# A change to a kernel

A Trainium2 kernel in raw Bass. Each change is traced through the code before it is run; then its result is given, and at the end why.

## The inputs

From the reference program:

~~~python
D_MODEL = 1024
BATCH = 1
SEQ = 256
DEPTH = 2
HEAD_DIM = 64
BLOCK_Q = 128
ROPE_THETA = 10000.0
LN_EPS = 1e-5
N_SB_HEADS = D_MODEL // (2 * HEAD_DIM)
N_DSA_HEADS = D_MODEL // (2 * HEAD_DIM)
N_IDX_HEADS = 4
IDX_DIM = 64
DSA_TOPK_MAX = 256
N_DIFF_HEADS = D_MODEL // (2 * HEAD_DIM)
DIFF_DIM = HEAD_DIM
D_FF = ((-(-8 * D_MODEL // 3)) + 255) // 256 * 256
SB_W = N_SB_HEADS * HEAD_DIM
DSA_W = N_DSA_HEADS * HEAD_DIM
EVEN_SPLITS = (SB_W, SB_W, SB_W, DSA_W, HEAD_DIM, HEAD_DIM, N_IDX_HEADS * IDX_DIM, IDX_DIM, N_IDX_HEADS)
EVEN_IN = sum(EVEN_SPLITS)
EVEN_OUT = SB_W + DSA_W
DIFF_W = N_DIFF_HEADS * 2 * DIFF_DIM
N_EVEN = (DEPTH + 1) // 2
N_ODD = DEPTH // 2
ALPHA = (2 * DEPTH) ** 0.25
BETA = (8 * DEPTH) ** -0.25
F32 = jnp.float32
DEPTH_2 = 1
N_META = 16
HGRN_HEADS = 8
HGRN_EXPAND = 128
HGRN_FDIM = HGRN_HEADS * HGRN_EXPAND
HGRN_VDIM = D_MODEL
HGRN_HEAD_V = HGRN_VDIM // HGRN_HEADS
CONV_DIM = D_MODEL
CONV_WIDTH = 3
D_FF_2 = 2816
FFN_CONV_WIDTH = 3
def setup_inputs(seed=0):
    out = dict(first_inputs(seed))
    for name, value in second_inputs(seed + 1).items():
        if name != "x":
            out[name + "_2"] = value
    return out
def setup_inputs(seed=0):
    import zlib
    import numpy as np
    out = dict(_drawn_inputs(seed))
    spreads = {}
    factors = {'lam_q1': 187.456,
     'lam_k1': 36.576,
     'lam_q2': 8.0,
     'lam_k2': 8.0,
     'subln_g': 8.0,
     'lb_param_2': 8.0,
     'attn_norm_w_2': 2.86,
     'hgrn_norm_w_2': 31.603,
     'ffn_norm_w_2': 13.736,
     'ffn_conv_b_2': 20.764,
     'final_norm_w_2': 21.499}
    for name, (base, spread) in spreads.items():
        noise = np.random.default_rng([zlib.crc32(name.encode()), seed]).standard_normal(out[name].shape)
        drawn = base * np.exp(spread * noise) if base else spread * noise
        out[name] = jnp.asarray(drawn.astype(out[name].dtype))
    for name, factor in factors.items():
        out[name] = (out[name] * factor).astype(out[name].dtype)
    return out
~~~

## The kernel

This version passes the check below. Parts that the changes do not touch are left out, as marked.

~~~python
import math
from contextlib import ExitStack
import numpy as np
import concourse.bass as bass
from concourse import mybir
F32 = mybir.dt.float32
F32R = mybir.dt.float32r
I32 = mybir.dt.int32
ALU = mybir.AluOpType
ACT = mybir.ActivationFunctionType
P = 128
D = 1024
KT = D // P
T1 = 256
META = 16
T2 = META + T1
FF = 2816
FT = FF // P
UNIT = 1024
RAW = 8
SPLIT = 4
LEAD = 3
DEPTH = 2
# ... lines 24 to 31 left out
LEVELS = (64, 32, 16, 8, 4, 2, 1)
ROUND = 1.5 * 2.0 ** 23
SEGMENTS = [
# ... lines 35 to 61 left out
START, SPLIT_UNITS = starts()
MOD_UNITS = SEGMENTS[0][1]
LATE_UNITS = 8
SECTIONS = 6 * DEPTH
SIDE = SECTIONS - 3
# ... lines 67 to 129 left out
def build(nc, weights, side_weights, xT, metaT, vecs, consts, positions, out):
    with ExitStack() as ctx:
        def sb(name, shape, dt=F32, on=ctx):
            return on.enter_context(nc.sbuf_tensor(name, shape, dt))
        def sem(name):
            return ctx.enter_context(nc.semaphore(name))
        raw = sb("raw", [P, RAW, UNIT])
        whi = sb("whi", [P, SPLIT, UNIT], F32R)
        wlo = sb("wlo", [P, SPLIT, UNIT], F32R)
        x = sb("x", [P, KT, T2])
        xa = sb("xa", [P, KT, T1])
        cst = sb("cst", [P, NCST])
        vec = sb("vec", [P, NVEC])
        mods = sb("mods", [P, 2 * 6 * KT])
        small = sb("small", [P, 96])
        affine = sb("affine", [P, 3, 4, KT])
# ... lines 146 to 154 stand in the diff
        meta_pairs = sb("meta_pairs", [META, HEADS, META])
        with ExitStack() as ffn:
            hhi = sb("hhi", [P, KT, T2], F32R, ffn)
            hlo = sb("hlo", [P, KT, T2], F32R, ffn)
            ahi = sb("ahi", [P, FT, T2], F32R, ffn)
            alo = sb("alo", [P, FT, T2], F32R, ffn)
        free_hhi = sb("free_hhi", [P, KT * T2])
        free_hlo = sb("free_hlo", [P, KT * T2])
# ... lines 163 to 180 stand in the diff
        def rec_tok(n):
            return side_conv[0:META, 0:D] if n == 0 else free_hhi[:, D * (n - 1):D * n]
        def state(n):
            return free_hlo[:, D * n:D * n + D]
# ... lines 185 to 188 left out
        load_done = [sem(f"load_done{n}") for n in range(RAW // 2)]
        acc_free = [sem(f"acc_free{n}") for n in range(4)]
        names = """hi_ready lo_ready units_done small_loaded cst_loaded x_loaded pos_loaded act_step dve_step pool_step
            csilu_ready first_used side_loaded0 side_loaded1 side_done side_used mods_done mods_ready affine_ready xa_ready x_norm h_f32 hhi_ready h_ready angles_ready trig_ready
            mean_ready d_ready sq_ready var_ready std_ready vt_mm vt_read rope_mm rope_done
# ... lines 194 to 200 left out
        S = {n: sem(n) for n in names}
        (hi_ready, lo_ready, units_done, small_loaded, cst_loaded, x_loaded, pos_loaded, act_step, dve_step, pool_step,
         csilu_ready, first_used, side_loaded0, side_loaded1, side_done, side_used, mods_done, mods_ready, affine_ready, xa_ready, x_norm, h_f32, hhi_ready, h_ready, angles_ready, trig_ready,
         mean_ready, d_ready, sq_ready, var_ready, std_ready, vt_mm, vt_read, rope_mm, rope_done,
# ... lines 205 to 218 left out
        def lin(i, m, per=8):
            return m if i is None else i * per + m
# ... lines 221 to 226 left out
            def wait(self, back=0):
                self.eng.wait_ge(self.s, lin(self.i, self.n - back, self.per))
        def each(eng, n, fn, head=0, tail=0, steps=None, per=0):
# ... lines 230 to 233 left out
            if rounds:
                first = steps.n if steps else 0
# ... lines 236 to 247 left out
        def unit_loaded(eng, i, m):
            c = (m + MOD_UNITS + (LATE_UNITS if m >= SEG["even"] else 0)) // RAW + 1
            eng.wait_ge(load_done[((m + MOD_UNITS) % RAW) // 2], lin(i, 16 * c, 16))
# ... lines 251 to 265 left out
        SEG = {name: n for name, n, _ in SEGMENTS}
# ... lines 267 to 270 left out
        def _(sp):
            sp.dma_start(vec[:, :], vecs).then_inc(small_loaded, 16)
            sp.dma_start(pos[:, :], positions.partition_broadcast(P)).then_inc(pos_loaded, 16)
            slots = RAW // 2
            def load(s, chunk):
                sp.dma_start(raw[:, 2 * s:2 * s + 2, :].rearrange("p a b -> p (a b)"), weights[chunk])\
                    .then_inc(load_done[s], 16)
# ... lines 278 to 283 left out
            for name, n, kind in SEGMENTS:
                first, split0, _ = START[name]
                chunks = min(n // 2, CHUNKS - slots - first // 2)
                def follow(i, j):
                    if kind == "mod":
                        sp.wait_ge(first_used, lin(i, (MOD_UNITS if name == "late" else 0) + 2 * j + 2))
                    else:
                        sp.wait_ge(lo_ready, lin(i, split0 + 2 * j + 2))
                    load((first // 2 + j) % slots, lin(i, first // 2 + j + slots, slots))
# ... lines 293 to 306 left out
        def _(act):
            st = Steps(act, act_step)
            A = nc.scalar.activation
            def split(i, m):
# ... lines 311 to 313 left out
                A(whi[:, m % SPLIT, :], raw[:, (m + MOD_UNITS) % RAW, :], ACT.Copy).then_inc(hi_ready, 1)
            def prime(seg):
                for m in range(LEAD):
                    split(None, START[seg][1] + m)
# ... lines 318 to 324 stand in the diff
            def copy_hi(H, t):
                for n in range(KT):
                    act.wait_ge(h_f32, 8 * H + n + 1)
                    A(hhi[:, n, 0:t], tile[:, n % 4, 0:t], ACT.Copy).then_inc(hhi_ready, 1)
            def norm(L, t, eps, deviations=True):
                view = x[:, :, T2 - t:T2]
                nc.scalar.preload_act_table_set("natural_log_exp_and_others")
                for half in range(2):
# ... lines 333 to 336 left out
                    elif L == 5:
                        for n in range(4 * half, 4 * half + 4):
                            acc_read(act, None, START["out2"][2] + n)
# ... lines 340 to 343 left out
                    sq = big[:, 0, 4 * half * t:4 * half * t + 4 * t].rearrange("p (k t) -> p k t", k=4)
# ... lines 345 to 362 left out
            act.wait_ge(small_loaded, 32)
            A(small[:, 0:KT], V("c", 0, KT), ACT.Silu).then_inc(csilu_ready, 1)
            act.wait_ge(angles_ready, 1)
            A(trig[:, 0, :], tile[:, 2, 0:T1], ACT.Sin).then_inc(trig_ready, 1)
# ... lines 367 to 374 stand in the diff
                    unit_done(act, i, m0 + j)
                    A(qkv[:, mine(i, j), 0:T1], acc[(a0 + j) % 4][:, 0:T1], ACT.Copy)\
                        .then_inc(acc_free[(a0 + j) % 4], 1)
                segment(seg, unit)
            to_qkv("even")
# ... lines 380 to 390 left out
            for h in range(HEADS):
# ... lines 392 to 394 left out
                e = lev[:, 0, 384 * (h % 2):384 * (h % 2) + 384]
# ... lines 396 to 400 left out
                if h >= 1:
                    stick_weights(h - 1)
                if h >= 3 and h % 2 == 1:
# ... lines 404 to 409 stand in the diff
                    act.wait_ge(idx_mm, 2 * qt + n + 1)
                    A(big[:, qt, 2 * n * w:2 * n * w + 2 * w], acc[2 * qt + n][:, 0:2 * w], ACT.Relu,
                      scale=0.125).then_inc(relu_done, 1)
            def softmax(t0, turns, comps, after):
                for t in range(turns + 3 * comps):
                    if t < turns:
                        w = P * ((t // comps) % 2 + 1)
                        act.wait_ge(s_masked, t0 + t + 1)
                        s = lev[:, 1, 256 * (t % 8):256 * (t % 8) + w]
                        A(s, s, ACT.Exp, bias=small[:, 16 + t % 8:17 + t % 8], scale=-1.0,
                          accum_out=small[:, 24 + t % 8:25 + t % 8]).then_inc(p_exp, 1)
                    g, r = divmod(t - 3 * comps + 1, comps)
                    if g >= 0 and r == 0 and g < 16:
# ... lines 423 to 428 left out
                        A(lev[:, 2, half], turned[g % 2][:, 0:w], ACT.Copy).then_inc(pt_ready, 1)
# ... lines 430 to 438 left out
            def ffn_tiles(seg, f, t):
                _, m0, a0 = START[seg]
# ... lines 441 to 444 left out
                def unit(i, j):
                    k = j // 2
                    if j % 2 == 0:
                        unit_done(act, i, m0 + j)
                        if k >= 2:
                            acc_read(act, i, a0 + j - 3)
                        A(side[:, k % 2, 0:t], acc[(a0 + j) % 4][:, 0:t], ACT.Silu)\
# ... lines 452 to 454 left out
                segment(seg, unit, head=4)
# ... lines 456 to 466 left out
            A(small[:, 52:54], aux[3][:, 0:2], ACT.Exp).then_inc(lam_exp, 1)
# ... lines 468 to 471 left out
            def diff_square(h):
                act.wait_ge(o_copied, h + 1)
                A(big[:, 1, 256 * h:256 * h + 256], big[:, 0, 256 * h:256 * h + 256], ACT.Square).then_inc(o_sq, 1)
# ... lines 475 to 479 left out
            for n in range(6):
# ... lines 481 to 487 left out
                if n >= 2:
                    k = n - 2
                    act.wait_ge(on_f32, k + 1)
                    A(hhi[:, 2 * k:2 * k + 2, 0:T1],
                      big[:, 0, 512 * k:512 * k + 512].rearrange("p (k t) -> p k t", k=2), ACT.Copy).then_inc(o_hi, 1)
# ... lines 493 to 501 left out
            def conv_unit(i, j):
# ... lines 503 to 506 left out
                if r == 0:
                    if k >= 2:
                        acc_read(act, i, a0c + j - 7)
                    A(side[:, k % 2, :], bank[:, 0:T2], ACT.Copy).then_inc(acc_free[(a0c + j) % 4], 1)
# ... lines 511 to 516 left out
            def gate_unit(i, j):
                k, r = divmod(j, 2)
                unit_done(act, i, m0g + j)
                if r == 0:
                    if k >= 2:
                        act.wait_ge(conv_out, 8 + k - 1)
                    A(side[:, k % 2, :], acc[(a0g + j) % 4][:, 0:T2], ACT.Sigmoid).then_inc(sig_ready, 1)
# ... lines 524 to 533 left out
            def qfv_unit(i, j):
                unit_done(act, i, m0q + j)
                b = (a0q + j) % 4
                if j < 8:
# ... lines 538 to 541 left out
                    A(side[:, j % 2, :], acc[b][:, 0:T2], ACT.Sigmoid).then_inc(sig_ready, 1)
# ... lines 543 to 546 left out
                else:
                    A(big[:, 2, (j - 16) * T2:(j - 15) * T2], acc[b][:, 0:T2], ACT.Copy).then_inc(acc_free[b], 1)
# ... lines 549 to 568 left out
            A(small[:, 80:88], G[:, :, META + P - 1], ACT.Exp).then_inc(last_exp, 1)
            for n in range(4):
                act.wait_ge(kd_mm, n + 1)
                rows = META if n < 2 else P
                A(lev[0:rows, 1, 512 * n:512 * n + 512], aux[n][0:rows, :], ACT.Copy).then_inc(kd_read, 1)
# ... lines 574 to 576 left out
            for h in range(HEADS):
                act.wait_ge(out_mm, h + 1)
                A(lev[:, 0, T2 * h:T2 * h + T2], acc[h % 4][:, 0:T2], ACT.Square).then_inc(head_sq, 1)
            for h in range(HEADS + 2):
                if h < HEADS:
# ... lines 582 to 584 left out
                    st(A(side[:, h % 2, :], aux[h % 2][:, 0:T2], ACT.Ln, bias=RMS_EPS))
                if 1 <= h <= HEADS:
                    st.wait(1 if h < HEADS else 0)
                    A(side[:, (h - 1) % 2, :], side[:, (h - 1) % 2, :], ACT.Exp, scale=-0.5).then_inc(head_std, 1)
# ... lines 589 to 591 left out
            segment("out2", lambda i, j: None)
            norm(5, T2, RMS_EPS, False)
            copy_hi(5, T2)
            _, m0f, a0f = START["ffn2"]
            def silu(i, k):
# ... lines 597 to 599 left out
                A(side[:, k % 2, :], conv[:, k % 2, :], ACT.Silu).then_inc(gate_act, 1)
# ... lines 601 to 615 left out
            segment("ffn2", ffn2_unit, head=4)
            high(None, FT - 2)
            high(None, FT - 1)
            segment("down2", lambda i, j: None)
            norm(6, T1, RMS_EPS, False)
        @block.vector
        def _(dve):
            st = Steps(dve, dve_step)
            v = nc.vector
            def split(i, m):
                dve.wait_ge(hi_ready, lin(i, m + 1))
                v.tensor_tensor(wlo[:, m % SPLIT, :], raw[:, (m + MOD_UNITS) % RAW, :], whi[:, m % SPLIT, :].bitcast(F32),
                                ALU.subtract).then_inc(lo_ready, 1)
            def prime(seg):
                for m in range(LEAD):
                    split(None, START[seg][1] + m)
# ... lines 632 to 638 stand in the diff
                    fn(i, j)
                each(dve, SEG[seg], unit, max(head, 4 if m0 == 0 else 0), LEAD if seg in ("even", "down2") else 0, steps, per)
            def low(dst, src, high):
                return v.tensor_tensor(dst, src, high.bitcast(F32), ALU.subtract)
            def add_mods(group, sections, parts):
                dve.wait_ge(mods_done, sections)
                for n, (a, b, one) in enumerate(parts):
                    bias = V("b_mod", a, b - a)
                    ins = v.scalar_tensor_tensor(mods[:, a:b], aux[3][:, a:b], float(one), bias, ALU.add, ALU.add)
                    if n == len(parts) - 1:
                        ins.then_inc(mods_ready, 1)
                dve.wait_ge(mods_ready, group)
# ... lines 651 to 660 left out
            MODULATION = {0: (0, 0), 1: (0, 3), 2: (1, 0), 3: (1, 3)}
            def modulate(H, n):
                layer, s = MODULATION[H]
                v.tensor_scalar(tile[:, n % 4, 0:T1], x[:, n, META:T2], M(layer, s + 1, n), M(layer, s, n),
                                ALU.mult, ALU.add).then_inc(h_f32, 1)
# ... lines 666 to 671 left out
            def prepare_affine(L):
                layer, s_ = MODULATION[L + 1]
                scale, shift = M(layer, s_ + 1, 0, 8), M(layer, s_, 0, 8)
# ... lines 675 to 677 left out
                v.tensor_tensor(affine[:, L, 1, :], affine[:, L, 1, :], shift, ALU.add).then_inc(affine_ready, 1)
# ... lines 679 to 707 left out
            st(v.tensor_scalar(turns, ang, 1.0 / (2 * math.pi), ROUND, ALU.mult, ALU.add))
            st.wait()
            st(v.tensor_scalar(turns, turns, -ROUND, None, ALU.add))
            for part in TWO_PI:
                st.wait()
                st(v.scalar_tensor_tensor(ang, turns, -part, ang, ALU.mult, ALU.add))
# ... lines 714 to 719 left out
            v.tensor_scalar(tile[:, 2, 0:T1], tile[:, 2, 0:T1], -1.0, math.pi / 2, ALU.mult, ALU.add)\
                .then_inc(angles_ready, 1)
            st(v.tensor_tensor(small[:, 72:80], V("lb", 0, KT), V("lb", KT, KT), ALU.max))
            st.wait()
            v.tensor_tensor(small[:, 56:64], V("lb", 0, KT), small[:, 72:80], ALU.subtract)
            v.tensor_tensor(small[:, 64:72], V("lb", KT, KT), small[:, 72:80], ALU.subtract).then_inc(lb_diff, 1)
            dve.wait_ge(lb_exp, 1)
            st(v.tensor_tensor(small[:, 72:80], small[:, 56:64], small[:, 64:72], ALU.add))
            st.wait()
            st(v.reciprocal(small[:, 72:80], small[:, 72:80]))
            st.wait()
            st(v.tensor_tensor(small[:, 56:64], small[:, 56:64], small[:, 72:80], ALU.mult))
            st.wait()
            st(v.tensor_scalar(small[:, 64:72], small[:, 56:64], -1.0, 1.0, ALU.mult, ALU.add))
            st(v.tensor_scalar(small[:, 48:49], V("subln_g"), 1.0 - LAMBDA_INIT, None, ALU.mult))
# ... lines 735 to 738 left out
            st(v.memset(mod_sums[0], 0.0))
            st(v.memset(mod_sums[1], 0.0))
            dve.wait_ge(csilu_ready, 1)
            st.wait()
            for u in range(MOD_UNITS):
                if u % 2 == 0:
                    dve.wait_ge(load_done[(u % RAW) // 2], 16 * (u // RAW + 1))
                if u >= 1:
                    dve.wait_ge(first_used, u)
# ... lines 748 to 773 stand in the diff
                    t_ = qkv[:, tr, 0:T1]
                    src = acc[r_ % 4][:, 256:512] if doubled else t_
                    a, b = big[:, 2, 512 * (r_ % 2):512 * (r_ % 2) + 256], big[:, 2, 512 * (r_ % 2) + 256:512 * (r_ % 2) + 512]
                    st(v.tensor_tensor(a, src, trig[:, 0, :], ALU.mult))
                    st(v.tensor_tensor(b, acc[r_ % 4][:, 0:256], trig[:, 1, :], ALU.mult))
# ... lines 779 to 784 stand in the diff
                    dve.wait_ge(sb_mm, h - 1)
                v.scalar_tensor_tensor(stick_w[h % 2], acc[h % 3][:, 0:384], 0.0,
                                       C("past_neg", 384), ALU.min, ALU.add).then_inc(xmin_done, 1)
            def out_low(g, n):
                dve.wait_ge(o_hi, g + 1)
                low(hlo[:, g, 0:T1], aux[n % 2][:, 0:T1], hhi[:, g, 0:T1]).then_inc(o_done, 1)
            for h in range(HEADS):
                dve.wait_ge(abs_done, h + 1)
                if h >= 2:
                    dve.wait_ge(tri_done, h - 1)
                s_ = side_conv[:, 384 * (h % 2):384 * (h % 2) + 384]
# ... lines 796 to 801 stand in the diff
                st.wait()
                v.tensor_tensor(s_, s_, C("past", 384), ALU.mult).then_inc(sp_ready, 1)
                if h >= 3 and h % 2 == 1:
# ... lines 805 to 810 stand in the diff
                st(v.tensor_scalar(small[:, 32 + 4 * qt:36 + 4 * qt], wi, 0.5, None, ALU.mult))
            st.wait()
            for n in range(4):
                for qt in range(2):
                    w = P * (qt + 1)
                    dve.wait_ge(relu_done, 2 * qt + n % 2 + 1)
                    sc = lev[:, 0, 256 * qt:256 * qt + w]
                    at_ = (2 * (n % 2) + n // 2) * w
                    rl = big[:, qt, at_:at_ + w]
                    wi = small[:, 32 + 4 * qt + n:33 + 4 * qt + n]
                    if n == 0:
                        st(v.tensor_scalar(sc, rl, wi, None, ALU.mult))
                    else:
                        st.wait(1)
                        st(v.scalar_tensor_tensor(sc, rl, wi, sc, ALU.mult, ALU.add))
            scores = [lev[:, 0, 256 * qt:256 * qt + P * (qt + 1)] for qt in range(2)]
            masks = [C("causal", P * (qt + 1), at=P * (1 - qt)) for qt in range(2)]
            for qt in range(2):
                st.wait(1)
                st(v.tensor_tensor(scores[qt], scores[qt], masks[qt], ALU.add))
            for n in range(TOPK // 8):
                for qt in range(2):
                    st.wait(1)
                    st(v.max(small[:, 40:48] if qt == 0 else small[:, 80:88], scores[qt]))
                for qt in range(2):
                    st.wait(1)
                    best = small[:, 40:48] if qt == 0 else small[:, 80:88]
# ... lines 838 to 841 left out
            for qt in range(2):
                st.wait(1)
                st(v.tensor_tensor(scores[qt], scores[qt], masks[qt], ALU.add))
            st.wait()
            def softmax(t0, turns, comps, mask, after):
                def scale(t):
                    dve.wait_ge(p_exp, t0 + t + 1)
                    inv = small[:, 32 + t % 8:33 + t % 8]
                    st(v.reciprocal(inv, small[:, 24 + t % 8:25 + t % 8]))
                    st.wait()
                    w = P * ((t // comps) % 2 + 1)
                    s = lev[:, 1, 256 * (t % 8):256 * (t % 8) + w]
# ... lines 854 to 857 left out
                    else:
                        st(v.tensor_tensor(inv, inv, small[:, 54:55], ALU.mult))
                        st.wait()
                        first = lev[:, 1, 256 * ((t - 1) % 8):256 * ((t - 1) % 8) + w]
                        v.scalar_tensor_tensor(first, s, inv, first, ALU.mult, ALU.add).then_inc(p_ready, 1)
                base = 0 if comps == 1 else 16
                for t in range(turns + 3 * comps + 1):
                    if t < turns:
# ... lines 866 to 869 left out
                        v.tensor_tensor_reduce(lev[:, 1, 256 * (t % 8):256 * (t % 8) + w], acc[t % 3][:, 0:w],
                                               mask((t // comps) % 2), -0.125, 3e38, ALU.add, ALU.min,
                                               small[:, 16 + t % 8:17 + t % 8]).then_inc(s_masked, 1)
# ... lines 873 to 875 left out
            dve.wait_ge(side_done, 3)
# ... lines 877 to 882 left out
            def residual_wide(seg, L, gate):
                _, m0, a0 = START[seg]
                def unit(i, j):
                    unit_done(dve, i, m0 + j)
                    bank = acc[(a0 + j) % 4]
                    if gate is not None:
                        v.scalar_tensor_tensor(x[:, j, META:T2], bank[:, 0:T1], M(*gate, j), xa[:, j, :],
                                               ALU.mult, ALU.add).then_inc(acc_free[(a0 + j) % 4], 1)
# ... lines 891 to 896 left out
            def residual_deep(seg, L, gate, base):
# ... lines 898 to 901 left out
                for n in range(KT):
# ... lines 903 to 907 left out
                    if gate is not None:
                        v.scalar_tensor_tensor(x[:, n, META:T2], bank[:, 0:T1], M(*gate, n), xa[:, n, :],
                                               ALU.mult, ALU.add).then_inc(y_read, 1)
                    else:
                        v.tensor_tensor(x[:, n, META:T2], bank[:, META:T2], x[:, n, META:T2], ALU.add)\
                            .then_inc(y_read, 1)
            def ffn_tiles(seg, f):
                _, m0, a0 = START[seg]
# ... lines 916 to 919 left out
                def unit(i, j):
# ... lines 921 to 924 left out
                    else:
                        unit_done(dve, i, m0 + j)
# ... lines 927 to 929 left out
                        v.tensor_tensor(tile[:, k % 4, 0:T1], side[:, k % 2, 0:T1], acc[(a0 + j) % 4][:, 0:T1],
                                        ALU.mult).then_inc(acc_free[(a0 + j) % 4], 1)
                segment(seg, unit, head=4)
                low_part(None, FT - 2)
                low_part(None, FT - 1)
            add_mods(2, 6, [(16, 24, 1), (24, 32, 0), (32, 48, 1)])
            prepare_affine(0)
            residual_wide("out0", 0, (0, 2))
            normalize(0)
            ffn_tiles("ffn0", 0)
            add_mods(3, 8, [(48, 56, 0), (56, 64, 1)])
# ... lines 941 to 943 left out
            def rope_tile(i, j):
                t = j - 3
                if i is None and not 0 <= t < 16:
# ... lines 947 to 949 left out
                a, b = (big[:, 2, 512 * (t % 2) + c:512 * (t % 2) + c + 256] for c in (0, 256))
                st(v.tensor_tensor(a, t_, trig[:, 0, :], ALU.mult))
                st(v.tensor_tensor(b, aux[t % 4][:, 0:256], trig[:, 1, :], ALU.mult))
# ... lines 953 to 959 stand in the diff
            dve.wait_ge(lam_exp, 1)
            st(v.tensor_tensor(small[:, 54:55], small[:, 53:54], small[:, 52:53], ALU.subtract))
            st.wait()
            st(v.tensor_scalar(small[:, 54:55], small[:, 54:55], -LAMBDA_INIT, None, ALU.add))
            st.wait()
            def diff_copy(h):
                dve.wait_ge(pv_mm, 16 + 2 * h + 2)
                v.tensor_copy(big[:, 0, 256 * h:256 * h + 256], aux[h % 2][:, 0:T1]).then_inc(o_copied, 1)
            def diff_out(t):
                h, r = divmod(t - 9, 4)
                if r == 0 and 0 <= h < 7:
                    diff_copy(h)
            softmax(16, 32, 2, lambda qt: masks[qt], diff_out)
            diff_copy(7)
            for n in range(4):
                part = slice(512 * n, 512 * n + 512)
                dve.wait_ge(ms_std, n + 1)
                v.scalar_tensor_tensor(big[:, 0, part], big[:, 0, part], small[:, 48:49], big[:, 2, part],
                                       ALU.mult, ALU.mult).then_inc(on_f32, 1)
            for n in range(4):
                dve.wait_ge(o_hi, 8 + n + 1)
                low(hlo[:, 2 * n:2 * n + 2, 0:T1], big[:, 0, 512 * n:512 * n + 512].rearrange("p (k t) -> p k t", k=2),
# ... lines 982 to 987 stand in the diff
            def rms(L, H, w):
                dve.wait_ge(std_ready, L + 1)
                h_tiles(H, T2, lambda n: v.scalar_tensor_tensor(
                    tile[:, n % 4, :], x[:, n, :], V(w, n), rstd[:, :], ALU.mult, ALU.mult).then_inc(h_f32, 1))
            rms(4, 4, "attn_w")
            _, m0c, a0c = START["conv"]
            YB, GA, VT = (big[:, n, :].rearrange("p (k t) -> p k t", k=KT) for n in range(3))
            Q, K, G = (qkv[:, 8 * n:8 * n + 8, :] for n in range(3))
            def convolve(src, dst, w, bias):
                if bias is None:
                    st(v.tensor_scalar(dst, src[:, 2:2 + T2], w(2), None, ALU.mult))
                else:
                    st(v.tensor_scalar(dst, src[:, 2:2 + T2], w(2), bias, ALU.mult, ALU.add))
                st.wait()
                st(v.scalar_tensor_tensor(dst, src[:, 1:1 + T2], w(1), dst, ALU.mult, ALU.add))
                st.wait()
                return v.scalar_tensor_tensor(dst, src[:, 0:T2], w(0), dst, ALU.mult, ALU.add)
            def conv_unit(i, j):
# ... lines 1006 to 1009 left out
                if r == 1:
                    unit_done(dve, i, m0c + j)
                    acc_read(dve, i, a0c + j - 1)
                    v.tensor_tensor(padded[:, k % 2, 2:2 + T2], side[:, k % 2, :], bank[:, 0:T2], ALU.mult)\
# ... lines 1014 to 1016 left out
                    st(convolve(padded[:, k % 2, :], conv[:, k % 2, :],
                                lambda tap: vec[:, at(kk, wcol + KT * tap)], None))
                if r == 2:
                    unit_done(dve, i, m0c + j)
                    st.wait()
                    v.tensor_tensor(conv[:, k % 2, :], conv[:, k % 2, :], bank[:, 0:T2], ALU.mult)\
                        .then_inc(acc_free[b], 1)
                if r == 3:
                    acc_read(dve, i, a0c + j - 1)
                    acc_read(dve, i, a0c + j)
                    v.tensor_tensor(YB[:, kk, :], conv[:, k % 2, :], tile[:, k % 2, :], ALU.mult)\
                        .then_inc(conv_out, 1)
            dve.wait_ge(pads_ready, 1)
            segment("conv", conv_unit, head=8, steps=st, per=6)
            _, m0g, a0g = START["gates"]
# ... lines 1032 to 1046 left out
            def distances(n):
                b = LEVELS[n]
                g, m = level_blocks(n, G), level_blocks(n, level_tiles(n))
                first, second, end = (Ellipsis, slice(0, b)), (Ellipsis, slice(b, 2 * b)), (Ellipsis, slice(b - 1, b))
# ... lines 1051 to 1054 left out
            def qfv_unit(i, j):
                b = (a0q + j) % 4
                if j < 8:
                    unit_done(dve, i, m0q + j)
                    dve.wait_ge(sig_ready, 8 + j + 1)
                    v.tensor_tensor(Q[:, j, :], side[:, j % 2, :], acc[b][:, 0:T2], ALU.mult).then_inc(acc_free[b], 1)
                elif j < 16:
                    k = j - 8
                    acc_read(dve, i, a0q + j)
                    v.tensor_scalar(G[:, k, :], tile[:, j % 2, :], small[:, 64 + k:65 + k], small[:, 56 + k:57 + k],
                                    ALU.mult, ALU.add).then_inc(f_ready, 1)
                    dve.wait_ge(f_ready, k + 1)
                    v.tensor_scalar(K[:, k, :], G[:, k, :], -1.0, 1.0, ALU.mult, ALU.add).then_inc(k_ready, 1)
# ... lines 1068 to 1143 left out
            for h in range(HEADS + 3):
                if h < HEADS:
# ... lines 1146 to 1148 left out
                    v.tensor_tensor(conv[:, h % 2, :], VT[:, h, :], side[:, h % 2, :], ALU.mult).then_inc(head_scaled, 1)
# ... lines 1150 to 1197 left out
        def _(pe):
# ... lines 1199 to 1204 left out
            def wide(seg, t, ready=None, before=0, tiles=1, ahead=None, head=1):
                _, m0, a0 = START[seg]
# ... lines 1207 to 1220 left out
            def deep(seg, f, t):
                _, m0, a_end = START[seg]
# ... lines 1223 to 1236 left out
            def mod_section(s_):
                if s_ < 3:
                    pe.wait_ge(first_used, KT * (s_ + 1))
                else:
                    pe.wait_ge(side_done, s_ - 2)
                for k in range(KT):
                    q = KT * s_ + k
                    ins = mm(aux[3][:, q:q + 1], mod_sums[s_][:, P * k:P * k + P], C("ones", 1), start=True, stop=True)
                ins.then_inc(mods_done, 1)
            def stats(L, t, between=None, deviations=True):
                view = x[:, :, T2 - t:T2]
                if deviations:
                    for n in range(KT):
                        if L in NORM_WIDE:
                            acc_read(pe, None, START[NORM_WIDE[L]][2] + n)
                        else:
                            pe.wait_ge(y_read, 8 * NORM_DEEP[L] + n + 1)
                        ins = mm(aux[0][:, 0:t], C("mean"), view[:, n, :], start=n == 0, stop=n == KT - 1)
                    ins.then_inc(mean_ready, 1)
                if between:
                    between()
                for half in range(2):
                    pe.wait_ge(sq_ready, 2 * L + half + 1)
                    for n in range(4 * half, 4 * half + 4):
                        ins = mm(aux[1][:, 0:t], C("mean"), big[:, 0, n * t:n * t + t], start=n == 0, stop=n == KT - 1)
                ins.then_inc(var_ready, 1)
# ... lines 1263 to 1278 left out
            def rope(items, base):
                for r, (tr, doubled) in enumerate(items):
                    if r >= 4:
                        pe.wait_ge(rope_done, base + r - 3)
# ... lines 1283 to 1298 left out
            def suffix_sums(h):
                pe.wait_ge(sp_ready, h + 1)
                s_ = side_conv[:, 384 * (h % 2):384 * (h % 2) + 384]
                o = acc[h % 3]
                mm(o[:, 0:T1], C("tri"), s_[:, 0:T1], start=False, stop=False, skip_group_check=True)
                mm(o[:, P:T1], C("neg8"), s_[:, T1:384], start=False, stop=False, skip_group_check=True)
                mm(o[:, T1:384], C("tri"), s_[:, T1:384], start=False, stop=True, skip_group_check=True)\
# ... lines 1306 to 1314 left out
                mm(o[:, P:T1], even_tok(1)[:, 64 * h:64 * h + 64], w[:, T1:384], start=False, stop=True,
                   skip_group_check=True).then_inc(sb_mm, 1)
            pe.wait_ge(rope_done, 8)
            pe.wait_ge(vt_read, 3)
# ... lines 1319 to 1326 stand in the diff
                if h >= 1:
                    stick_sum(h - 1)
            stick_sum(HEADS - 1)
            pe.wait_ge(xmin_done, 8)
# ... lines 1331 to 1338 left out
            def softmax(t0, turns, comps, q_k, values, out_bank):
# ... lines 1340 to 1347 left out
                def turn(g):
# ... lines 1349 to 1352 left out
                    for s_ in range(g % 2 + 1):
                        ins = nc.tensor.transpose(turned[g % 2][:, P * s_:P * s_ + P],
                                                  lev[:, 1, 256 * (t % 8) + P * s_:256 * (t % 8) + P * s_ + P], C("ident"))
                    ins.then_inc(tp_mm, 1)
                def weigh(g):
# ... lines 1358 to 1360 left out
                    for s_ in range(n):
                        ins = mm(o, values(g, s_), lev[:, 2, 256 * (g % 2) + P * s_:256 * (g % 2) + P * s_ + P],
                                 start=s_ == 0, stop=s_ == n - 1)
# ... lines 1364 to 1376 left out
                return qkv[p0:p0 + 64, 12 + h // 2, :], qkv[p0:p0 + 64, 16, :]
            def sparse_out(g):
                h, qt = divmod(g, 2)
                if qt == 0 and h % 2 == 0:
# ... lines 1381 to 1386 stand in the diff
            wide("out0", T1, o_done)
            stats(0, T1)
            wide("ffn0", T1, h_ready, 8)
            mod_section(6)
            mod_section(7)
            pe.wait_ge(mods_ready, 3)
            deep("down0", 0, T1)
            stats(1, T1)
            def turn_tile(i, j):
                t = j - 2
                if i is None and not 0 <= t < 16:
                    return
                acc_read(pe, i, START["odd"][2] + t)
                pe.wait_ge(rope_done, lin(i, 8 + t - 3))
# ... lines 1401 to 1407 stand in the diff
            mm(aux[3][:, 0:2], C("ones", rows=64), small[0:64, 50:52], start=True, stop=True).then_inc(lam_sum, 1)
            for a in range(START["odd"][2] + 20, START["odd"][2] + 24):
                acc_read(pe, None, a)
# ... lines 1411 to 1423 left out
            softmax(16, 32, 2, diff_qk, lambda g, s_: diff_tok(s_)[:, P * (g // 2):P * (g // 2) + P], diff_out)
            pe.wait_ge(s_masked, 48)
            for n in range(4):
                pe.wait_ge(o_sq, 2 * n + 2)
# ... lines 1428 to 1434 stand in the diff
            stats(4, T2, None, False)
            wide("conv", T2, h_ready, 32)
            wide("gates", T2)
            wide("qfv", T2)
            VT = big[:, 2, :].rearrange("p (k t) -> p k t", k=KT)
            a0q = START["qfv"][2]
# ... lines 1441 to 1530 left out
        def _(pool):
# ... lines 1532 to 1535 left out
            def sum_section(e, last_chunk):
                total = mod_sums[3 + e]
                for k in range(KT):
# ... lines 1539 to 1549 left out
                    else:
                        ins.then_inc(side_done, 1)
                    if k % 2 == 1 and chunk + 2 <= last_chunk:
                        if k < KT - 1:
                            used.wait()
                        else:
                            pool.wait_ge(side_done, e + 1)
# ... lines 1557 to 1563 left out
            pool.wait_ge(first_used, MOD_UNITS - 2)
# ... lines 1565 to 1569 left out
            nc.gpsimd.tensor_scalar(xa[:, :, :], x[:, :, META:T2], ALPHA, 0.0, ALU.mult, ALU.add).then_inc(xa_ready, 1)
            pool.wait_ge(o_done, 8)
            pool.wait_ge(side_done, 3)
# ... lines 1573 to 1579 left out
            pool.wait_ge(side_done, 6)
# ... lines 1581 to 1590 left out
            for n in range(len(LEVELS)):
                pool.wait_ge(decay_ready, n + 1)
                m, k_ = level_blocks(n, level_tiles(n)), level_blocks(n, qkv[:, 8:16, :])
                first = (Ellipsis, slice(0, LEVELS[n]))
                nc.gpsimd.tensor_tensor(m[first], m[first], k_[first], ALU.mult).then_inc(level_k, 1)
# ... lines 1596 to 1605 left out
def kernel(**inputs):
# ... lines 1607 to 1612 left out
    even = np.concatenate([w_even, np.zeros((D, 20 * P - w_even.shape[1]), np.float32)], 1)
# ... lines 1614 to 1661 left out
~~~

## The check

Each version is built for the chip and then run in the instruction-level simulator with its race detector on. The run must end, and the outputs must be finite and agree with the reference within bounds. A version can fail by a data race, a semaphore race, a deadlock, NaN or inf, wrong values, a read of memory that it has not written, or a refusal by the build. The simulator fills memory that was never written with NaN and refuses most reads of bytes that still belong to an earlier tile.

## Change 1, to the kernel above

~~~diff
--- before.py
+++ after.py
@@ -146,9 +146,9 @@
         pos = sb("pos", [P, T1], I32)
         trig = sb("trig", [P, 2, T1])
         tile = sb("tile", [P, 4, T2])
-        pairs_of = sb("side_conv", [P, 4, T2])
-        side = pairs_of[:, 0:2, :]
-        conv = pairs_of[:, 2:4, :]
+        beside = sb("side_conv", [P, 4, T2])
+        side = beside[:, 0:2, :]
+        conv = beside[:, 2:4, :]
         padded = sb("padded", [P, 2, 2 + T2])
         std = sb("std", [P, T2])
         rstd = sb("rstd", [P, T2])
@@ -163,18 +163,18 @@
         qkv = sb("qkv", [P, 24, T2])
         big = sb("big", [P, 3, KT * T2])
         lev = sb("lev", [P, 3, KT * T2])
+        side_conv = beside[:, :, :].rearrange("p k t -> p (k t)")
         def flat4(a):
             return qkv[:, a:a + 4, :].rearrange("p k t -> p (k t)")[:, 0:D]
         mod_sums = [
             flat4(0), flat4(4),
-            big[:, 0, 0:D], big[:, 1, 0:D], flat4(20), lev[:, 0, 1088:1088 + D],
+            big[:, 2, 0:D], big[:, 1, 0:D], flat4(20), lev[:, 0, 1088:1088 + D],
             lev[:, 0, 0:D], lev[:, 0, 1088:1088 + D],
-            big[:, 2, 1088:1088 + D], lev[:, 0, 0:D], lev[:, 0, 1088:1088 + D], big[:, 1, 0:D],
+            big[:, 2, 1088:1088 + D], lev[:, 0, 0:D], lev[:, 0, 1088:1088 + D], side_conv[:, 0:D],
         ]
         mod_ring = [lev[:, 1, 0:2 * D], lev[:, 2, 0:2 * D]]
         def even_tok(n):
             return big[:, n, 1088:1600]
-        side_conv = pairs_of[:, :, :].rearrange("p k t -> p (k t)")
         stick_w = [big[:, n, 1600:1984] for n in range(2)]
         def diff_tok(n):
             return free_hlo[:, D * n:D * n + D]
@@ -318,7 +318,7 @@
             def segment(seg, fn, head=0, steps=None, per=0):
                 m0 = START[seg][1]
                 def unit(i, j):
-                    if i is not None or m0 + j + LEAD < SPLIT_UNITS:
+                    if i is not None or m0 + j + LEAD < (SEG["even"] if seg == "even" else SPLIT_UNITS):
                         split(i, m0 + j + LEAD)
                     fn(i, j)
                 each(act, SEG[seg], unit, max(head, 4 if m0 == 0 else 0), LEAD if seg in ("even", "down2") else 0, steps, per)
@@ -367,8 +367,8 @@
             A(trig[:, 1, :], tile[:, 3, 0:T1], ACT.Sin).then_inc(trig_ready, 1)
             act.wait_ge(lb_diff, 1)
             A(small[:, 56:72], small[:, 56:72], ACT.Exp).then_inc(lb_exp, 1)
+            prime("even")
             copy_hi(0, T1)
-            prime("even")
             def to_qkv(seg):
                 _, m0, a0 = START[seg]
                 def unit(i, j):
@@ -404,6 +404,7 @@
                     stick_out(h // 2 - 1)
             stick_weights(HEADS - 1)
             stick_out(3)
+            prime("out0")
             for qt in range(2):
                 w = P * (qt + 1)
                 for n in range(2):
@@ -632,7 +633,7 @@
             def segment(seg, fn, head=0, steps=None, per=0):
                 m0 = START[seg][1]
                 def unit(i, j):
-                    if i is not None or m0 + j + LEAD < SPLIT_UNITS:
+                    if i is not None or m0 + j + LEAD < (SEG["even"] if seg == "even" else SPLIT_UNITS):
                         if m0 + j + LEAD >= SPLIT:
                             dve.wait_ge(units_done, lin(i, m0 + j + LEAD - SPLIT + 1))
                         split(i, m0 + j + LEAD)
@@ -748,26 +749,21 @@
                 total = mod_sums[u // KT]
                 v.scalar_tensor_tensor(total, raw[:, u % RAW, :], small[:, u % KT:u % KT + 1], total,
                                        ALU.mult, ALU.add).then_inc(first_used, 1)
+            prime("even")
             add_mods(1, 2, [(0, 8, 0), (8, 16, 1)])
             dve.wait_ge(x_loaded, 32)
             dve.wait_ge(trig_ready, 2)
             h_tiles(0, T1, lambda n: modulate(0, n))
-            prime("even")
             nothing = lambda i, j: None
-            def late_sum(i, j):
-                if i is None and j == SEG["even"] - LEAD - 1:
-                    first = START["late"][0]
-                    st(v.memset(mod_sums[2], 0.0))
-                    st.wait()
-                    for k in range(KT):
-                        u = first + k
-                        if k % 2 == 0:
-                            dve.wait_ge(load_done[(u % RAW) // 2], 16 * (u // RAW + 1))
-                        if k >= 1:
-                            dve.wait_ge(first_used, MOD_UNITS + k)
-                        v.scalar_tensor_tensor(mod_sums[2], raw[:, u % RAW, :], small[:, k:k + 1], mod_sums[2],
-                                               ALU.mult, ALU.add).then_inc(first_used, 1)
-            segment("even", late_sum)
+            def late_sum(k):
+                u = START["late"][0] + k
+                if k % 2 == 0:
+                    dve.wait_ge(load_done[(u % RAW) // 2], 16 * (u // RAW + 1))
+                if k >= 1:
+                    dve.wait_ge(first_used, MOD_UNITS + k)
+                v.scalar_tensor_tensor(mod_sums[2], raw[:, u % RAW, :], small[:, k:k + 1], mod_sums[2],
+                                       ALU.mult, ALU.add).then_inc(first_used, 1)
+            segment("even", nothing)
             def rope(items, base):
                 for r_, (tr, doubled) in enumerate(items):
                     dve.wait_ge(rope_mm, base + r_ + 1)
@@ -779,6 +775,8 @@
                     st.wait()
                     v.tensor_tensor(t_, a, b, ALU.add).then_inc(rope_done, 1)
             rope(EVEN_ROPE, 0)
+            dve.wait_ge(rope_done, 8)
+            st(v.memset(mod_sums[2], 0.0))
             def stick_exponents(h):
                 dve.wait_ge(tri_done, h + 1)
                 if h >= 2:
@@ -796,6 +794,7 @@
                 st(v.tensor_scalar(s_, acc[h % 3][:, 0:384], 0.125, 0.0, ALU.mult, ALU.max))
                 if h >= 1:
                     stick_exponents(h - 1)
+                late_sum(h)
                 dve.wait_ge(soft_done, h + 1)
                 st.wait()
                 st(v.tensor_tensor(s_, s_, lev[:, 0, 384 * (h % 2):384 * (h % 2) + 384], ALU.add))
@@ -805,6 +804,7 @@
                     out_low(h // 2 - 1, h // 2 - 1)
             stick_exponents(HEADS - 1)
             out_low(3, 3)
+            prime("out0")
             dve.wait_ge(vt_read, 3)
             for qt in range(2):
                 wi = even_tok(2)[:, 256 + 128 * qt + 64:256 + 128 * qt + 68]
@@ -953,7 +953,7 @@
                 st.wait()
                 v.tensor_tensor(t_, a, b, ALU.add).then_inc(rope_done, 1)
             segment("odd", rope_tile, head=3, steps=st, per=16)
-            add_mods(4, 12, [(64, 72, 1), (72, 80, 0), (80, 96, 1)])
+            add_mods(4, 11, [(64, 72, 1), (72, 80, 0), (80, 88, 1)])
             prepare_affine(2)
             v.tensor_tensor(small[0:64, 50:52], vec[0:64, VEC["lam"]:VEC["lam"] + 4:2],
                             vec[0:64, VEC["lam"] + 1:VEC["lam"] + 4:2], ALU.mult).then_inc(lam_prod, 1)
@@ -982,6 +982,7 @@
                     hhi[:, 2 * n:2 * n + 2, 0:T1]).then_inc(o_done, 1)
             residual_wide("out1", 2, (1, 2))
             normalize(2)
+            add_mods(5, 12, [(88, 96, 1)])
             ffn_tiles("ffn1", 1)
             residual_deep("down1", 3, (1, 5), 1)
             normalize(3, last=True)
@@ -1319,8 +1320,8 @@
             logits(0)
             logits(1)
             for h in range(HEADS):
-                if h in (3, 5, 7):
-                    mod_section(2 + (h - 3) // 2)
+                if h in (4, 6):
+                    mod_section(1 + h // 2)
                 suffix_sums(h)
                 if h + 2 < HEADS:
                     logits(h + 2)
@@ -1381,6 +1382,7 @@
                     pe.wait_ge(o_done, 4 + h // 2 - 1)
                 p0 = 64 * (h % 2)
                 return aux[(h // 2) % 2][p0:p0 + 64, P * qt:P * qt + P]
+            mod_section(2)
             mod_section(5)
             pe.wait_ge(relu_done, 4)
             softmax(0, 16, 1, sparse_qk, lambda g, s_: even_tok(2)[:, P * s_ + 64:P * s_ + P], sparse_out)
@@ -1401,7 +1403,7 @@
                 mm(aux[t % 4][:, 0:256], C("rot"), qkv[:, mine(i, t), 0:T1], start=True, stop=True).then_inc(rope_mm, 1)
             wide("odd", T1, h_ready, 16, ahead=turn_tile, head=2)
             pe.wait_ge(rope_done, 24)
-            for s_ in range(8, SECTIONS):
+            for s_ in range(8, SECTIONS - 1):
                 mod_section(s_)
             pe.wait_ge(mods_ready, 4)
             pe.wait_ge(lam_prod, 1)
@@ -1428,7 +1430,7 @@
                 mm(acc[n][:, :], C("mean_v"), big[:, 1, 512 * n:512 * n + 512], start=True, stop=True)\
                     .then_inc(ms_mm, 1)
             wide("out1", T1, o_done, 8, 2)
-            stats(2, T1)
+            stats(2, T1, lambda: mod_section(11))
             wide("ffn1", T1, h_ready, 24)
             deep("down1", 1, T1)
             stats(3, T1)
~~~

### Trace

1. Hunks in order.
   - Allocation: `pairs_of` becomes `beside`, and `side_conv` is built before `mod_sums`. `mod_sums[2]` goes from `big[:,0,0:D]` to `big[:,2,0:D]`, and `mod_sums[11]` from `big[:,1,0:D]` to `side_conv[:,0:D]`.
   - ACT: the split bound in "even" changes, `prime("even")` moves before `copy_hi(0, T1)`, and `prime("out0")` is added after `stick_out(3)`.
   - DVE: same bound, `prime("even")` moves before `add_mods(1,...)`, and `late_sum` becomes one call per head. The memset of `mod_sums[2]` moves after rope, and `prime("out0")` follows `out_low(3, 3)`. Group 4 of the mods shrinks to 11 sections, and group 5 reads columns 88:96.
   - PE: sections 3 and 4 at h=4 and 6, section 2 before 5, section 11 inside `stats(2)`. Among the buffers touched: `raw`, `whi`, `wlo`, `aux[3]`; among the semaphores: `first_used`, `mods_done`, `mods_ready`.

2. Rename and order of definition. `side_conv` is used in the `mod_sums` list and is now defined above it. It is 4*272 = 1088 columns wide, so `[:,0:1024]` fits. `rec_tok` uses the same name later. Legal.

3. Does moving `prime("even")` produce a cycle? ACT primes after `lb_exp`. The DVE has already passed `dve.wait_ge(lb_exp, 1)` when it starts its 16 mod products, which free the raw slots that SP refills. ACT's splits need only loads, and the DVE's splits need `hi_ready` 1, 2, 3. Neither waits on later work of the other. Closed.

4. Split bounds. "even" has 20 units, as `20 * P` columns in the host code indicates. At j=0 unit 3 is split, at j=16 unit 19, and at j=17 the condition 20 < 20 stops it. `prime("out0")` then splits three units from `START["out0"][1]`, and the out0 segment continues at +3. If that start is 20, as the bound implies, no unit is missed or split twice. The split slots 0 to 2 last served even units 16 to 18, consumed by PE long before the stick loop ends, since the logits need qkv. Closed by that chain.

5. Raw slots for the late units. SP refills behind them on `first_used` of 18, 20, 22, 24, given by the eight `late_sum` calls with h = 0..7. The out0 primes come after these on DVE and after the stick work on ACT. No wait runs backward. Closed.

6. Is `big[:,2,0:D]` free when it is cleared? `rope` writes and reads `a` and `b` at columns 0:512 and 512:1024. The last read of each ends with `.then_inc(rope_done, 1)`, and the added `dve.wait_ge(rope_done, 8)` stands before the memset. `even_tok(2)` starts at 1088, so it is apart. The overwrite is ordered.

7. Does the first product see the cleared buffer? The writer is `st(v.memset(mod_sums[2], 0.0))`. The reader is `late_sum(0)`, a `scalar_tensor_tensor` with `mod_sums[2]` as both input and output. DVE order from the memset on:
   - function definitions only;
   - h=0: `dve.wait_ge(abs_done, 1)`;
   - `h >= 2` is false, so no `tri_done` wait;
   - `st(v.tensor_scalar(s_, ...))`, which increments the step semaphore but waits for nothing;
   - `h >= 1` is false, so `stick_exponents` and its waits are skipped;
   - `late_sum(0)`: k % 2 == 0 gives a `load_done` wait, and k >= 1 is false, so no `first_used` wait;
   - the product is issued;
   - only then `dve.wait_ge(soft_done, 1)` and `st.wait()`.
   The removed block had `st(v.memset(mod_sums[2], 0.0))` directly followed by `st.wait()`. That wait was deleted with it.

8. Could `abs_done` or `load_done` carry the memset's completion indirectly? `abs_done` comes from work on the logits; PE starts there after `rope_done` 8 and `vt_read` 3. Rope finished before the memset, and nothing printed makes the memset visible to PE or ACT before `late_sum(0)`, for the only DVE increments from the memset up to that product are on `dve_step`, for which only the DVE waits. The late loads by SP follow `lo_ready` of even units, older than the memset. Neither carries it.

9. Does DVE queue order suffice? The Trainium skill's page on VectorE states that the DRAIN does not make a same-engine read-after-write safe and that a semaphore is needed; its measurements say one intervening op hides the stale read on silicon, and one `tensor_scalar` does intervene here. That speaks for the values on a chip, not for an ordering the detector can recognise. The kernel orders its own DVE dependencies explicitly: `a` and `b` in rope with `st.wait()`, score accumulation with `st.wait(1)` even with an op between, successive late products with `first_used`. The `rope_done` wait added here serves a same-engine dependency too. So the pair memset and product 0 is unordered, write against read and write against write.

10. Later products. At h=1 `dve.wait_ge(first_used, 17)` holds for product 0; at h=4 the value is 20, at h=7 it is 23. PE's section 2 waits for `first_used` of 24. Only the first link is open.

11. Section order and counts. PE issues 0, 1, 3, 4, 2, 5, so `mods_done` reaches 6 before `add_mods(2, 6, ...)` passes. Columns 16:24 of `aux[3]` are written by section 2 in time. Section 3 reads `big[:,1,0:D]` at h=4, before the relu overwrites those columns. Closed.

12. Section 11. Group 4 now needs 11 sections and covers 64:88, which holds the out1 gate at 64:72 and the affine inputs at 72:88. Group 5 reads 88:96 after `mods_done` 12, issued in the middle of `stats(2)`, with no dependence on group 5. `mods_ready` reaches 5. The down1 gate is used later, and PE reaches deep work only behind the ffn1 tiles that DVE makes after group 5. No cycle.

13. `side_conv[:,0:D]` as Pool's last total. Pool's ordering against ffn0's readers of `side` rests on left-out Pool lines, so this stays undecided. The ffn1 write to `side` follows PE's `unit_done`, after section 11's read, and that side is closed.

14. Weighing. The missing wait between the memset and `late_sum(0)` lies on a straight path, is independent of timing, and is met in the first trip of the stick loop. The Pool overlap is only possible and would come later. Values would likely be right in execution, but the race detector is expected to report the unordered accesses to `big[:,2,0:1024]`.

Verdict before the run: it fails with a data race (chance of passing: 5 in 100).

### Result

The version failed with a data race.

~~~text
RaceCondition: Single-core race (core 0)
READ(big) without proper synchronization with prior op WRITE(big) which is DVE instruction #106, but this READ is only synchronized with DVE instructions through #105.
Prior Instruction I-2937 : DVE Memset wait:S[rope_done]>=8 out=[dt.float32@big_set+4352:[[6528, 128], [1, 1024]]] mode=Const constant=0  update:S[dve_step]++1
Current Instruction I-2941 : DVE TensorScalarPtr wait:S[load_done2]>=80 out=[dt.float32@big_set+4352:[[6528, 128], [1, 1024]]] in=[dt.float32@raw_set+4096:[[8192, 128], [1, 1024]], dt.float32@small_set:[[96, 128], [1, 1]], dt.float32@big_set+4352:[[6528, 128], [1, 1024]]] op0=AluOpType.mult reverse0=False op1=AluOpType.add reverse1=False apply_transpose=False is_tensor_scalar_addr=False is_scalar_tensor_tensor=True is_tensor_tensor_scan=False negate_second_output=False  update:S[first_used]++1
~~~

## Trying a fix

Step 7 found it. I-2937 is the memset, DVE #106, at `big` offset 4352 = 2 * 2176, so `mod_sums[2]`; its only update is `dve_step`. I-2941 is `late_sum(0)`, waiting only for `load_done2` and synchronized through #105. The repair must restore the wait on that step.

~~~diff
--- before.py
+++ after.py
@@ -778,4 +778,5 @@
             dve.wait_ge(rope_done, 8)
             st(v.memset(mod_sums[2], 0.0))
+            st.wait()
             def stick_exponents(h):
                 dve.wait_ge(tri_done, h + 1)
~~~

The added `st.wait()` covers the memset's own `dve_step` increment before `late_sum(0)` is issued, and later products already wait on `first_used`. It changes no count, needs no space and waits only on earlier DVE work, so it adds no cycle. The remaining risk is a fault hidden so far: Pool's last total in `side_conv[:, 0:D]` against the ffn0 uses of `side`, which rests on left-out lines. That risk is moderate. Chance of passing: 80 in 100.

The patched version failed with a data race.

~~~text
RaceCondition: Single-core race (core 0)
WRITE(lev) without proper synchronization with prior op READ(lev) which is Pool instruction #187, but this WRITE is only synchronized with Pool instructions through #167.
Prior Instruction I-12055 :  PL TensorTensor wait:S[side_used]>=120 out=[dt.float32@side_conv_set:[[1088, 128], [1, 1024]]] in=[dt.float32@side_conv_set:[[1088, 128], [1, 1024]], dt.float32@lev_set+2176:[[6528, 128], [1, 1024]]] op=AluOpType.add  update:S[side_used]++1
[cut]
~~~

### A second try, on top of the first

The first fault is gone and another that it hid now shows. Pool #187, I-12055, adds `lev` from offset 2176, which is `mod_ring[0]`, into `side_conv`, the total of section 11 (e = 8). The message is cut before the writer; it is likely the DVE's `tensor_tensor_reduce` of `softmax(16, ...)`, whose first turns write `lev[:, 1, 256 * (t % 8)...]`. PE's section 11 waits for `side_done` of 9, and `add_mods(4, 12, ...)` carried that to DVE. With 11, DVE knows Pool only to #167, likely section 10's end, and section 11 moved into `stats(2)`. The repair must order Pool's last ring read before this softmax. A direct wait for `side_done` of 9 there does so and keeps section 11's matmuls late; `dve.wait_ge(side_done, 3)` is the printed precedent. ACT's writes to `lev` follow DVE's turns, so one wait serves both.

~~~diff
--- before.py
+++ after.py
@@ -971,4 +971,5 @@
                 if r == 0 and 0 <= h < 7:
                     diff_copy(h)
+            dve.wait_ge(side_done, 9)
             softmax(16, 32, 2, lambda qt: masks[qt], diff_out)
             diff_copy(7)
~~~

Sections 3 to 11 give nine increments of `side_done`, so 9 means that Pool has finished with both halves of `mod_ring`. Before the change DVE reached this softmax only after the same Pool work, through `mods_done` of 12, so a deadlock is unlikely. `mod_sums[11]` stays in `side_conv` until PE reads it in `stats(2)`. The risks are a cut message that names another writer, or a later fault around section 11 or `aux[3]`; both look small. Chance of passing: 86 in 100.

The patched version passed the check.

The run confirms that both patched lines together satisfy the check; the patched version was not run on a chip. The patch cures both faults: each wait adds an order that was missing. It gives up the overlap of Pool's last section with the second softmax. Group 5 and the late section 11 on PE remain. The second try guessed at left-out lines for #167 and for ACT's writes to `lev[:, 2]`. The writer in the cut message is inferred too: the pass shows that the missing order lay between Pool's section 11 and this softmax, not which instruction was reported.

## Why change 1 failed

The deciding rule is that a same-engine read after write on VectorE needs a semaphore wait or an explicit drain. The Trainium skill's VectorE page says that the DRAIN after every DVE op does not make such a read safe. Before the change, the `st.wait()` between the memset and the first product protected the pair.

On a chip the stale read is unlikely: the `tensor_scalar` on `s_` is issued between the two, and the page measures that one intervening DVE op removes the stale read. That is a measurement, not a guarantee, and this kernel's failing form was not run on a chip.

The second fault has its own rule: a buffer may be overwritten only after a wait that covers its last readers on other engines, directly or through a chain of waits. A count that one stage waits for can be the only cover for a later stage's buffer. The old count of 12 sections ordered the softmax's writes to `lev` after Pool's reads of `mod_ring`, although the add itself reads only `aux[3]` and the bias in `vec`, and nothing of `lev`.

The trace in hindsight. Steps 7 and 8 decided the first fault, and step 9 applied the right rule.

Step 12 is incomplete. It checked columns and cycles when group 4 went from 12 sections to 11. It did not ask what `side_done` 9 had protected: Pool's `mod_ring` lies in `lev[:,1]` and `lev[:,2]`, where the later softmax writes. The second run met a race on `lev`, and the patched version passed once DVE waited for that count.

Step 4 inferred the out0 start of 20 from the split bound. Step 13 rested on left-out Pool lines; the patched version keeps `side_conv[:,0:D]` as a total, and the simulator reported nothing there.

To carry over. When an accumulator's clear is moved away from its first accumulate on VectorE, trace the first trip with its guards (`k >= 1`, `h >= 2`) false, and find a wait that covers the clear itself. When a waited count is lowered, list every buffer that the old count protected.
